# A change to a kernel

A Trainium2 kernel in Tile. Each change is traced through the code before it is run; then its result is given, and at the end why.

## The inputs

From the reference program:

~~~python
D_MODEL = 1024
BATCH = 1
SEQ = 512
DEPTH = 2
CHUNK = 64
N_MIXERS = 2
N_CONV_LAYERS = (DEPTH + 1) // 2
N_SSD_LAYERS = DEPTH // 2
N_MOD = 6
EPS = 1e-6
SC_WIDTH = 3
M_EXPAND = 2
M_D_INNER = M_EXPAND * D_MODEL
M_HEAD_DIM = 64
M_N_HEADS = M_D_INNER // M_HEAD_DIM
M_N_GROUPS = 8
M_HEADS_PER_GROUP = M_N_HEADS // M_N_GROUPS
M_D_STATE = 128
M_CONV_WIDTH = 4
M_CONV_DIM = M_D_INNER + 2 * M_N_GROUPS * M_D_STATE
M_IN_DIM = M_D_INNER + M_CONV_DIM + M_N_HEADS
SSD_CHUNK = CHUNK
D_FF = -(-8 * D_MODEL // (3 * 256)) * 256
kernel_name = "hybrid_shortconv_ssd_streaming_trunk"
_drawn_inputs = setup_inputs
def setup_inputs(seed: int = 0) -> dict:
    key = jax.random.key(seed)
    ks = jax.random.split(key, 20)
    f32 = jnp.float32
    nrm = lambda k, shape, scale: jax.random.normal(k, shape, f32) * scale
    dt_init = jnp.exp(jax.random.uniform(ks[11], (N_SSD_LAYERS, M_N_HEADS), f32,
                                         np.log(1e-3), np.log(1e-1)))
    return {
        "x": nrm(ks[0], (BATCH, SEQ, D_MODEL), 1.0),
        "c": nrm(ks[1], (BATCH, D_MODEL), 1.0),
        "ada_w": nrm(ks[2], (D_MODEL, DEPTH * N_MOD * D_MODEL), 0.5 * D_MODEL ** -0.5),
        "ada_b": nrm(ks[3], (DEPTH * N_MOD * D_MODEL,), 0.02),
        "norm_g": 1.0 + nrm(ks[4], (DEPTH, 4, D_MODEL), 0.02),
        "a_w_in": nrm(ks[5], (N_CONV_LAYERS, D_MODEL, 3 * D_MODEL), D_MODEL ** -0.5),
        "a_conv_w": nrm(ks[6], (N_CONV_LAYERS, SC_WIDTH, D_MODEL), SC_WIDTH ** -0.5),
        "a_w_out": nrm(ks[7], (N_CONV_LAYERS, D_MODEL, D_MODEL), D_MODEL ** -0.5),
        "m_w_in": nrm(ks[8], (N_SSD_LAYERS, D_MODEL, M_IN_DIM), D_MODEL ** -0.5),
        "m_conv_w": nrm(ks[9], (N_SSD_LAYERS, M_CONV_WIDTH, M_CONV_DIM), M_CONV_WIDTH ** -0.5),
        "m_conv_b": nrm(ks[10], (N_SSD_LAYERS, M_CONV_DIM), 0.02),
        "m_dt_bias": dt_init + jnp.log(-jnp.expm1(-dt_init)),
        "m_a_log": jnp.log(jax.random.uniform(ks[12], (N_SSD_LAYERS, M_N_HEADS), f32, 1.0, 16.0)),
        "m_d": 1.0 + nrm(ks[13], (N_SSD_LAYERS, M_N_HEADS), 0.1),
        "m_norm_g": 1.0 + nrm(ks[14], (N_SSD_LAYERS, M_D_INNER), 0.02),
        "m_w_out": nrm(ks[15], (N_SSD_LAYERS, M_D_INNER, D_MODEL), M_D_INNER ** -0.5),
        "f_w_in": nrm(ks[16], (DEPTH, D_MODEL, 2 * D_FF), D_MODEL ** -0.5),
        "f_w_out": nrm(ks[17], (DEPTH, D_FF, D_MODEL), D_FF ** -0.5),
    }
def setup_inputs(seed=0):
    import zlib
    import numpy as np
    out = dict(_drawn_inputs(seed))
    spreads = {}
    factors = {'norm_g': 2.715, 'm_conv_b': 8.0, 'm_d': 28.264, 'm_norm_g': 42.831}
    for name, (base, spread) in spreads.items():
        noise = np.random.default_rng([zlib.crc32(name.encode()), seed]).standard_normal(out[name].shape)
        drawn = base * np.exp(spread * noise) if base else spread * noise
        out[name] = __import__('jax').numpy.asarray(drawn.astype(out[name].dtype))
    for name, factor in factors.items():
        out[name] = (out[name] * factor).astype(out[name].dtype)
    return out
~~~

## The kernel

This version passes the check below. Parts that the changes do not touch are left out, as marked.

~~~python
from contextlib import ExitStack
import concourse.bass as bass
import concourse.tile as tile
from concourse import mybir
from concourse.masks import make_identity, make_upper_triangular
from concourse._compat import with_exitstack
F32 = mybir.dt.float32
F32R = mybir.dt.float32r
AF = mybir.ActivationFunctionType
ALU = mybir.AluOpType
AX = mybir.AxisListType
PSUM = bass.MemoryType.PSUM
DRAM = bass.MemoryType.DRAM
P = 128
T = 512
D = 1024
KD = D // P
DFF = 2816
NF = DFF // P
DIN = 2048
NH = 32
# ... lines 22 to 26 left out
HALVES = (slice(0, 256), slice(256, 512))
FULL = slice(0, 512)
MUL, ADD, SUB = ALU.mult, ALU.add, ALU.subtract
NS = 16
# ... lines 31 to 39 left out
):
    nc = tc.nc
    dma = nc.sync.dma_start
# ... lines 43 to 50 left out
    hp = ctx.enter_context(tc.tile_pool(name="hp", bufs=1))
    def mm_ps(name):
        return ps.tile([P, T], F32, tag="mm", name=name, bufs=4)
    def aux_ps(name, shape=(P, T)):
# ... lines 55 to 70 left out
    csil = consts.tile([P, KD], F32, name="csil")
# ... lines 72 to 79 left out
    def turned(rws, cls, n):
        pt = aux_ps("ptr")
        pe.transpose(pt[:, :n], rws[:n, :], ident[:n, :n])
        dve.tensor_copy(cls, pt[:, :n])
    def other_vectors(stage):
# ... lines 85 to 90 left out
        yield
        dve.tensor_copy(d_rows, d16.unsqueeze(2).to_broadcast([16, 2, HD]))
        yield
# ... lines 94 to 97 left out
        yield
# ... lines 99 to 102 left out
    def ada_madd(acc, w, k):
        if k == 0:
            dve.tensor_scalar(acc, w, csil[:, 0:1], None, MUL)
        else:
            dve.scalar_tensor_tensor(acc, w, csil[:, k:k + 1], acc, MUL, ADD)
    ada_p = []
    def make_four(four):
        pool.tensor_tensor(four[:, 0:64], ident[:, 0:64], ident[:, 64:128], ADD)
        pool.tensor_tensor(four[:, 64:96], four[:, 0:32], four[:, 32:64], ADD)
        for c0 in (0, 32, 96):
            pool.tensor_copy(four[:, c0:c0 + 32], four[:, 64:96])
    def ada_fold(acc, dst):
        dve.tensor_reduce(dst, acc.rearrange("p (b r) -> p b r", r=32), axis=AX.X, op=ADD, apply_transpose=True)
    def ada_fin(col0, part, bank=aux_ps):
        q = col0 // P
        pt = bank("ada_ps")
        pe.matmul(pt[:, :32], four, part, start=True, stop=True)
        yield
        for b in range(4):
            r = slice(b * 32, (b + 1) * 32)
            dve.tensor_tensor(mods[r, q:q + KD], pt[r, :32].rearrange("p (q b) -> p q b", b=4)[:, :, b],
                              adab[r, q:q + KD], ADD)
        s, r = divmod(q, 24)
        kind = r // 8
        if kind == 1:
            dve.scalar_tensor_tensor(acol[:, s * 8:s * 8 + KD], mods[:, q:q + KD], 1.0, ncol(s, 0, 0, KD), ADD, MUL)
        elif kind == 2:
            dve.tensor_mul(gcol[:, s * 8:s * 8 + KD], mods[:, q:q + KD], ncol(s, 1, 0, KD))
        yield
# ... lines 132 to 135 left out
    def ada_stage(j0, n, stage):
        res = []
        for b in range(2):
            c0 = b * D + j0 * P
            parts = []
            for q in range(n):
                st = stage()
                rows = slice(q * D // n, (q + 1) * D // n)
                dma(st, ada_w[rows, c0:c0 + n * P].rearrange("(k p) f -> p k f", p=P))
                parts.append(st)
# ... lines 146 to 152 stand in the diff
        for b in range(2):
            if b and j == 0:
                yield
            n = KD // len(staged[b])
            for k in range(KD):
# ... lines 158 to 161 left out
        yield
        act.copy(acc.rearrange("p a b -> p (a b)"), pa[:, :256])
        yield
        for b in range(2):
            pe.transpose(pa[:, 256 + b * P:256 + (b + 1) * P], acc[:, b, :], ident)
        yield
        sums = small(2)
        dve.tensor_reduce(sums, pa[:, 256:512].rearrange("p (b g r) -> p b g r", b=2, r=32)[:, :, :, 0],
                          axis=AX.X, op=ADD)
        dve.tensor_add(m2, sums, b2)
        dve.scalar_tensor_tensor(acol[:, j:j + 1], mods[:, 8 + j:9 + j], 1.0, ncol(0, 0, j), ADD, MUL)
        yield
    def split_w(src, dst, nk):
        act.copy(dst[:, 0, :nk, :], src)
        dve.tensor_tensor(dst[:, 1, :nk, :], src, dst[:, 0, :nk, :].bitcast(F32), SUB)
    def load_w(srcs, nk=KD, k0=0, later=None):
        st = wst_p.tile([P, 8, 256], F32, tag="wst", name="wst")
        o = 0
        for m, c0, n in srcs:
            dma(st[:, :nk, o:o + n], m[k0 * P:(k0 + nk) * P, c0:c0 + n].rearrange("(k p) f -> p k f", p=P))
            o += n
        res = []
        for b in range(o // P):
# ... lines 185 to 188 left out
            else:
                later.append((lambda sw=sw, w=w: act.copy(w[:, 0, :nk, :], sw),
                              lambda sw=sw, w=w: dve.tensor_tensor(w[:, 1, :nk, :], sw,
                                                                   w[:, 0, :nk, :].bitcast(F32), SUB)))
            res.append(w)
        return res
    def load_wo(m, hf, k0, nk, later=None, stage=None):
        src = m[k0 * P:(k0 + nk) * P, hf * T:(hf + 1) * T].rearrange("(k p) f -> p k f", p=P)
        if stage is None:
            st = wst_p.tile([P, 4, T], F32, tag="wst", name="wsto")
            dma(st[:, :nk, :], src)
        res = []
        for k in range(0, nk, 2):
# ... lines 202 to 204 left out
            else:
                sk = stage()
                dma(sk, src[:, k:k + 2, :])
# ... lines 208 to 211 left out
            res += [(k0 + k, w, 0), (k0 + k + 1, w, 1)]
        return res
    def load_lead(srcs, tile4, later=None):
        st = wst_p.tile([P, 8, 256], F32, tag="wst", name="wst")
        o = 0
        for m, c0, n in srcs:
            dma(st[:, :, o:o + n], m[:, c0:c0 + n].rearrange("(k p) f -> p k f", p=P))
# ... lines 219 to 223 left out
        for b in range(o // P):
            parts = [tile4([P, 2, 4, P], F32R, "whl4") for _ in range(2)]
            for i, w in enumerate(parts):
# ... lines 227 to 299 left out
""".split()
    LATE = 3
    def out_begin(s, w, get_act, K, gg, xn_tile, first, lead, after, stage=None, ys=None, held=None):
        ys = [None, None] if ys is None else ys
        held = {} if held is None else held
        mk = (mm_ps, aux_ps) if first == "mm" else (aux_ps, mm_ps)
        def mm_tiles(hf, ks, tiles, get=get_act):
# ... lines 307 to 329 left out
        class Boundary:
# ... lines 331 to 423 left out
            def lo(self, hi, j):
# ... lines 425 to 438 left out
            def run(self, step):
# ... lines 440 to 442 left out
                do = getattr(self, kind + ("_" if kind in ("yg", "xn", "u") else ""))
# ... lines 444 to 464 left out
        for part in (first, second):
# ... lines 466 to 471 left out
    class Units:
        FACTORS = {"P1": ("X", 0, "A"), "P2": ("X", 4, "B"), "P3": ("S", 0, "C"), "P4": ("Z", 4, "A"),
# ... lines 474 to 479 left out
        def cols(self, u, f, kh=None):
            c0 = u % 2 * DFF + (4 + u // 2 * 2 + f) * P
# ... lines 482 to 516 left out
        def moving(self, q, k, hl):
            if q in ("P1", "P2"):
                return self.h[k + (4 if q == "P2" else 0)][:, hl, HALVES[0]]
            if q == "P3":
                return self.h[4 + k][:, hl, HALVES[1]]
            i = ("P5", "P6", "P7", "P4").index(q)
            return self.tq[i // 2][:, i % 2, hl, k, :]
        def product(self, u, q):
            kind, k0, r = self.FACTORS[q]
            if q in self.FIRST:
                self.banks[r, u] = (aux_ps if r == "B" else mm_ps)(f"s{r}")
            dst, w = self.banks[r, u][:, HALVES[0]], self.wts[kind, u]
            for k in range(4):
                for i, (wl, al) in enumerate(((0, 0), (0, 1), (1, 0))):
                    pe.matmul(dst, w[:, wl, k0 + k, :], self.moving(q, k, al), skip_group_check=True,
# ... lines 532 to 536 left out
        def keep(self, u, r, f, part):
            act.copy(self.out_of(u, f)[:, part], self.banks[r, u][:, HALVES[0]])
        def c11(self, u):
            o, lo = self.out_of(u, 0), HALVES[0]
            dve.tensor_add(o[:, lo], self.banks["B", u][:, lo], o[:, lo])
        def c12(self, u):
            o, f, (lo, hi) = self.out_of(u, 0), 4 + u // 2 * 2, HALVES
            dve.tensor_add(o[:, hi], self.banks["C", u][:, lo], o[:, hi])
# ... lines 545 to 549 left out
        def c22(self, u):
            o, (lo, hi) = self.out_of(u, 1), HALVES
            dve.scalar_tensor_tensor(o[:, hi], self.banks["A", u][:, lo], -1.0, o[:, hi], MUL, SUB)
            if u % 2 == 0:
                act.activation(o[:, hi], o[:, hi], AF.Silu)
        def c21(self, u):
            o, f, lo = self.out_of(u, 1), 5 + u // 2 * 2, HALVES[0]
            act.activation(o[:, lo], self.banks["A", u][:, lo], AF.Copy if u % 2 else AF.Silu, scale=-1.0)
# ... lines 558 to 562 left out
    class Values:
        def __init__(self, h, tq, va, vb):
            self.h, self.tq, self.va, self.vb = h, tq, va, vb
            self.half = [slice(2 * b, 2 * b + 2) for b in range(2)]
        def value(self, j):
            dst = self.va[:, j, :] if j < 4 else self.vb[j // 2 - 2][:, j % 2, :]
# ... lines 569 to 571 left out
        def hi(self, i, src, ks=slice(0, 4), sign=1.0):
            act.activation(self.dst(i, ks)[0], src, AF.Copy, scale=sign)
        def lo(self, i, src, ks=slice(0, 4), sign=1.0):
            hi, lo = self.dst(i, ks)
            if sign == 1.0:
                dve.tensor_tensor(lo, src, hi.bitcast(F32), SUB)
            else:
                dve.scalar_tensor_tensor(lo, src, sign, hi.bitcast(F32), MUL, SUB)
        def first(self):
            va, (lo, hi) = self.va, HALVES
            dve.tensor_tensor(va[:, :, lo], va[:, :, lo], va[:, :, hi], SUB)
        def sums(self, b):
# ... lines 584 to 589 stand in the diff
            self.hi(3, vb[:, :, lo], k)
            self.lo(3, vb[:, :, lo], k)
    def whole():
# ... lines 593 to 601 stand in the diff
        sums_p, first_p = ExitStack(), ExitStack()
        gx = ph.enter_context(tc.tile_pool(name="gx", bufs=1, side="right", reuse_waits="tile"))
# ... lines 604 to 609 stand in the diff
        def gg_tile():
            return gx.tile([P, D], F32, tag="gg", name="gg", bufs=1)
        def tile4(shape, dtype, name):
# ... lines 613 to 620 left out
        ss = tmp.tile([P, 4], F32, tag="ss4", name="ss", bufs=1)
        xn = [hp.tile([P, D], F32, tag=f"h{4 + t}", name=f"xn{t}") for t in range(4)]
        lead_src = {}
        xf2s = ([ada_p[0].tile([P, 2, T], F32, tag="ada", name="xf") for _ in range(3)]
                + [gx.tile([P, 2, T], F32, tag="gg", name="xf", bufs=1)])
        def lead_load(kp, step=2):
            st = lead_src[kp] = wst_p.tile([P, 2, 768], F32, tag="wst", name="wst_l")
            for k in range(0, 2, step):
                yield
                for i, c0 in enumerate((D, 2 * D, 0)):
                    dma(st[:, k:k + step, i * 256:(i + 1) * 256],
                        w_in0[kp * 256 + k * P:kp * 256 + (k + step) * P, c0:c0 + 256]
                        .rearrange("(k p) f -> p k f", p=P))
            yield
# ... lines 635 to 638 left out
        def lead_split(kp, ks, q, part):
            w, src = lead[kp][q], lead_src[kp][:, ks, (slice(0, T), slice(T, 768))[q]]
            if part == 0:
                act.copy(w[:, 0, ks, :], src)
            else:
                dve.tensor_tensor(w[:, 1, ks, :], src, w[:, 0, ks, :].bitcast(F32), SUB)
        def rows_stat(t, cols, eng, acc):
            if eng is act:
                act.activation(xn[t][:, cols], xt[t][:, cols], AF.Square, accum_out=acc)
            else:
                dve.scalar_tensor_tensor(xn[t][:, cols], xt[t][:, cols], 1.0, xt[t][:, cols], MUL, MUL,
                                         accum_out=acc)
# ... lines 651 to 656 left out
        def rows_root(t, acc, bias=eps_t):
            act.activation(ss[:, t:t + 1], acc, AF.Sqrt, bias=bias, scale=1.0 / D)
# ... lines 659 to 661 left out
        def stage_cols(j0, n):
            cols = ada_stage(j0, n, lambda: actp.tile([P, 8 // n, n * P], F32, tag="a", name="ada_st0"))
            staged.extend([(q, cols) for q in range(n)])
        xf = [xf2s[j // 2][:, j % 2, :] for j in range(KD)]
# ... lines 666 to 673 left out
        def busy(dst, n):
            for _ in range(n):
                pe.matmul(dst, ident, ident, start=True, stop=True)
        def ffn_lead(i, tile4):
            w1 = f_w_in[i]
            return [lambda later=None, c0=c0: load_lead([(w1, c0, 256)], tile4, later) for c0 in (0, DFF, 256)]
        def all_of(loads):
            return lambda: [w for load in loads for w in load()]
        def ffn_after(i):
            return lambda: load_w([(f_w_in[i], DFF + 256, 256)])
        with tc.manual_schedule(engines={PE_ENGINE, mybir.EngineType.SP, mybir.EngineType.Activation,
# ... lines 685 to 691 left out
            load = lead_load(0, 1)
# ... lines 693 to 735 left out
            for j in range(KD - 1):
# ... lines 737 to 740 left out
            for j in range(KD - 1):
# ... lines 742 to 744 left out
            def acc_of(i):
                if lead_ps[i] is None:
                    lead_ps[i] = (aux_ps if i < 2 else mm_ps)("li")
                return lead_ps[i]
            def kmm(kk, i, parts):
                k = kk % 2
                w, c0 = (lead[kk // 2][0], i * P) if i < 4 else (lead[kk // 2][1], (i - 4) * P)
                for part in parts:
                    pe.matmul(acc_of(i), w[:, part // 2, k, c0:c0 + P], h[kk][:, part % 2, :],
                              start=(kk, part) == (0, 0), stop=(kk, part) == (KD - 1, 2))
            def step(name):
# ... lines 756 to 758 left out
                elif name == "q7":
                    xtr.append(aux_ps("xtr"))
# ... lines 761 to 763 left out
                    h.extend([hp.tile([P, 2, T], F32R, tag=f"h{j}", name=f"h{j}") for j in range(4, KD)])
# ... lines 765 to 790 left out
                elif name[:2] == "k0" and name[2] in "abc":
                    kmm(0, int(name[3]), ("abc".index(name[2]),))
                else:
                    kk, i = (int(q) for q in i.split("_"))
                    kmm(kk, i, (0, 1, 2))
                    if (kk, i) == (2, 5):
                        dma_s(rows[:24, 3, :], a_conv_w.rearrange("i k (r p) -> (i k r) p", p=P))
                        dma_s(dtb, m_dt_bias.rearrange("i (r p) -> (i r) p", p=1))
                    if (kk, i) == (4, 5):
# ... lines 800 to 806 stand in the diff
                return ada_steps()
            def ada_tile():
# ... lines 809 to 836 stand in the diff
                jp, kind = 2 + p // 3 * 2, (1, 2, 0)[p % 3]
                ws.extend(load_w([(w_in0, kind * D + jp * P, 256)], later=splits))
            def split(k):
# ... lines 840 to 855 left out
            def gate_b(j, psb):
# ... lines 857 to 859 left out
                acts.append(a)
                return lambda: dve.tensor_tensor(a[:, 1, :], u, a[:, 0, :].bitcast(F32), SUB)
            for name in OPENING.split():
# ... lines 863 to 869 stand in the diff
            gate_v(0, lead_ps[2])
            split(1)
            gate_v(1, lead_ps[3])
# ... lines 873 to 877 left out
            parts = out_begin(0, w_out0, lambda k: acts[k], KD, ggs, xn_tile, "aux", None,
                              ffn_after(0), ada_tile)
            for k in range(18):
# ... lines 881 to 894 left out
                elif i == 5:
                    lows.append(gate_b(jp, tiles[k - 1]))
                split(k + 2)
# ... lines 898 to 904 stand in the diff
                    next(vectors)
                if k in (7, 8, 13, 14):
                    next(fins[k // 13])
# ... lines 908 to 915 left out
            gate_b(KD - 1, tiles[17])()
# ... lines 917 to 919 left out
            next(fins[2])
# ... lines 921 to 923 left out
            next(fins[2])
            ops = next(parts[1])
            lead, todo = ffn_lead(0, tile4), [[] for _ in range(5)]
            ws0 = lead[0](todo[0])
            tail = [load_wo(w_out0, 0, KD - 2, 2, todo[3], ada_tile)]
            ws0 += lead[1](todo[1])
            tail.append(load_wo(w_out0, 1, KD - 4, 4, todo[4], ada_tile))
# ... lines 931 to 936 left out
        ffp = ph.enter_context(tc.tile_pool(name="ffp", bufs=1, reuse_waits="tile"))
        st_p = ExitStack()
        sa = st_p.enter_context(tc.tile_pool(name="sa", bufs=1, reuse_waits="tile"))
        s_first = [ffp.tile([P, 2, 4, P], F32R, tag="ffx", name="wss")]
        tq = [ffp.tile([P, 2, 2, 4, 256], F32R, tag="ffa", name="tq0")]
        s_first.append(ffp.tile([P, 2, 4, P], F32R, tag="ffy", name="wss"))
        tq.append(sa.tile([P, 2, 2, 4, 256], F32R, tag="wxa", name="tq1"))
        sums_w = sa.tile([P, 2, 2, 4, P], F32, tag="wxb", name="sg")
        s1t = sa.tile([P, NS // 2, 256], F32, tag="s1t", name="s1t")
        raw = [sa.tile([P, 4, T], F32, tag=f"raw{q}", name=f"raw{q}") for q in (3, 2, 1, 0)][::-1]
# ... lines 947 to 959 left out
        def xn_lead():
            xn = xns.pop(0)
            return xn[:, 0, :], xn[:, 1, :]
        ssd_lead = [lambda later, srcs=srcs: load_lead([(wm_in, c0, n) for c0, n in srcs], tile4l, later)
# ... lines 964 to 968 left out
        ys, held, bank = [[None] * 4, [None] * 4], {}, {}
        def load_pair(p):
            ws.extend(load_w([(f_w_in[0], p % 2 * DFF + (4 + p // 2 * 2) * P, 256)], later=splits))
# ... lines 972 to 974 left out
        def a_(name, p, n=1):
            if name == "s1":
                return s1t[:, p:p + n, :]
            q, o = divmod(2 * p, 4)
            v = raw[q][:, o:o + 2 * n, :].rearrange("p (i c) t -> p i c t", c=2)
            return v[:, :, int(name[2]) - 1, HALVES[int(name[1]) - 1]]
# ... lines 981 to 1005 left out
        def sums(n):
            for _ in range(n):
                have = len(fins)
                next(madds, None)
                if len(fins) > have:
                    todo.append(ada_end(have))
# ... lines 1012 to 1037 left out
        at = {item: q for q, item in enumerate(seq)}
# ... lines 1039 to 1042 left out
        def plain_load(hf, k0, src):
            dma(src, w2[k0 * P:(k0 + 2) * P, hf * T:(hf + 1) * T].rearrange("(k p) f -> p k f", p=P))
            return src
        def w_prep(item):
# ... lines 1047 to 1050 left out
            (i, p), _ = tiles_s[item[1]]
# ... lines 1052 to 1056 left out
            for sl, src in todo_w:
                act.copy(w[:, 0, sl, :], src)
                dve.tensor_tensor(w[:, 1, sl, :], src, w[:, 0, sl, :].bitcast(F32), SUB)
        def a_prep(item):
# ... lines 1061 to 1063 left out
            (i, p), _ = tiles_s[item[1]]
            src = a_(PRODUCTS[i][2], p, 2)
            act.copy(a[:, 0], src)
            dve.tensor_tensor(a[:, 1], src, a[:, 0].bitcast(F32), SUB)
            if i == 0:
                dve.tensor_tensor(a_("a11", p, 2), a_("s1", p, 2), a_("a11", p, 2), SUB)
            elif i == 1:
                dve.tensor_add(a_("a12", p, 2), a_("a12", p, 2), a_("a11", p, 2))
        def product(item):
            for sub in range(2):
                for q, (i, p) in enumerate(tiles_s[item[1]]):
                    r = PRODUCTS[i][0]
                    if (r, sub) not in bank:
                        bank[r, sub] = (aux_ps if r in "AB" else mm_ps)(f"c{r}")
# ... lines 1078 to 1083 left out
                    for k, (wl, al) in enumerate(((0, 0), (1, 0), (0, 1))):
                        pe.matmul(bank[r, sub], a[:, al, q, tk], w[:, wl, q, :], start=first and k == 0,
                                  stop=False, skip_group_check=True)
        def behind(q):
            for t in range(2):
# ... lines 1089 to 1094 left out
                elif q == at["s", 5 * per - 1]:
                    dve.tensor_tensor(held[1, t], held[1, t], bank["A", t], SUB)
# ... lines 1097 to 1099 left out
            for p in range(n_s):
# ... lines 1101 to 1104 left out
                if q == 9 + p:
                    dve.tensor_tensor(b_("b11", p), b_("b22", p), b_("b11", p), SUB)
        with tc.manual_schedule(engines={PE_ENGINE, mybir.EngineType.SP, mybir.EngineType.Activation,
                                         mybir.EngineType.DVE, mybir.EngineType.Pool}):
            part_of = Units(f_w_in[0], h, tq, sums_w, s_tile, lambda f: raw[f // 4][:, f % 4, :], gates,
                            raw_done, UN1)
# ... lines 1111 to 1118 stand in the diff
                vs.value(j)
            vs.first()
            vs.hi(0, va[:, :, lo_])
            rest(2)
            vs.value(4)
            vs.value(5)
            vs.lo(0, va[:, :, lo_])
            rest(1)
            vs.value(6)
            vs.value(7)
            for b in range(2):
                vs.sums(b)
            gate(1, lead_ps[1])
            rest(3)
            for b, k in enumerate(vs.half):
                vs.hi(1, vs.vb[b][:, :, hi_], k, -1.0)
                vs.lo(1, vs.vb[b][:, :, hi_], k, -1.0)
            rest(4)
            gate(2, lead_ps[4])
            vs.hi(2, va[:, :, hi_])
            vs.lo(2, va[:, :, hi_])
# ... lines 1140 to 1142 left out
            rest(5)
            gate(3, lead_ps[5])
            acc = [in_chunk(more[0], h)]
# ... lines 1146 to 1158 stand in the diff
            un, fu, pp = part_of, 4 + UN1, UN1 + 2
            for u in range(UN1):
                v = u - 1
# ... lines 1162 to 1165 left out
                    more_n = load_w([(f_w_in[0], (fu + 1) * P, P), (f_w_in[0], DFF + fu * P, P)], later=splits)
                for step in todo:
                    next(step, None)
# ... lines 1169 to 1176 stand in the diff
                    un.product(v, "P7")
                un.keep(u, "A", 0, lo_)
                un.product(u, "P5")
                if u:
                    un.c22(v)
                low_parts(1)
                un.product(u, "P2")
                un.keep(u, "C", 1, hi_)
# ... lines 1185 to 1191 stand in the diff
                    un.sum_s(u + 1)
                un.product(u, "P6")
                if u:
# ... lines 1195 to 1199 left out
                else:
                    un.split_y(u + 1)
                un.product(u, "P3")
# ... lines 1203 to 1209 stand in the diff
            un.c12(u)
            for op in splits[3]:
# ... lines 1212 to 1225 stand in the diff
            for op in splits[5]:
                op()
            up(fu, tiles[2])
            sums(2)
            tiles.append(in_chunk(more_n[2], h))
# ... lines 1231 to 1237 stand in the diff
            tiles = {2 + 2 * UN1 + 3: tiles[3]}
            last = 2 * NF - 7
            k0 = 2 + 2 * UN1 + 4
            ws = {k0 + i: w for i, w in enumerate(ws[2:])}
            splits = {k0 + i: op for i, op in enumerate(splits[5:])}
# ... lines 1243 to 1248 left out
            for k in range(k0, last + 1):
                if k % 2 == 0 and k + 4 <= last:
                    load_pair_at(k + 4)
                if k in (k0, k0 + 4, k0 + 8):
                    x_load((k - k0) // 4)
# ... lines 1254 to 1260 left out
                    gate(4 + 2 * q + j, tiles[k - 1])
                else:
                    up(2 + 2 * q + j, tiles[k - 1])
# ... lines 1264 to 1270 stand in the diff
                    assert next(madds, 0) == 0 and not ada_sets and not quarters
                    sums_p.close()
                    ph.enter_context(tc.tile_pool(name="gap", bufs=1, side="right", reuse_waits="tile")).tile(
                        [P, 216], F32, tag="gap", name="gap")
                    ao_p.append(ph.enter_context(tc.tile_pool(name="aop", bufs=3, side="right", reuse_waits="tile")))
                    ao_p[0].tile([P, 2, 2, 256], F32R, tag="ao", name="ao")
                    gotp = ph.enter_context(tc.tile_pool(name="gotp", bufs=1, side="right", reuse_waits="tile"))
# ... lines 1278 to 1286 left out
            rows_g = put_gates(2, mm_ps)
# ... lines 1288 to 1296 left out
            def tail_split(i):
                hf, k0 = tails[i]
                w = whl_p.tile([P, 2, 2, T], F32R, tag="whl", name="whlo")
                split_w(plain[hf, k0], w, 2)
                tail_w[hf] += [(k0 + kk, w, kk) for kk in range(2)]
            for q, item in enumerate(seq):
# ... lines 1303 to 1310 left out
                if q == 13:
                    plain[1, NS] = plain_load(1, NS, flat_half(s1t, 0))
                    plain[0, NS] = plain_load(0, NS, flat_half(s1t, 1))
# ... lines 1314 to 1319 left out
                if q == 27:
                    st_p.close()
                    lead_p.append(ph.enter_context(tc.tile_pool(name="leadp", bufs=16, reuse_waits="tile")))
                    xns += [tile4l([P, 2, T], F32, "xn") for _ in range(4)]
                    for load in ssd_lead[:2]:
                        leads += load(lead_ops)
                    for xn, (hf, k0) in zip(xns, tails):
                        plain[hf, k0] = plain_load(hf, k0, xn)
# ... lines 1328 to 1347 left out
    with ExitStack() as ph:
        core = ExitStack()
        yp = ph.enter_context(tc.tile_pool(name="yp", bufs=16, reuse_waits="tile"))
        ysp = ph.enter_context(tc.tile_pool(name="ysp", bufs=5, reuse_waits="tile"))
        sp = core.enter_context(tc.tile_pool(name="sp", bufs=1, reuse_waits="tile"))
# ... lines 1353 to 1360 left out
        def st1(name, bufs=1, shape=(P, T)):
            return sp.tile(list(shape), F32, name=name, tag=name, bufs=bufs)
        def dt_raw(psd):
            raw = t2("raw")[:NH, :]
# ... lines 1365 to 1433 left out
        class Group:
# ... lines 1435 to 1564 left out
            def split_sq(self):
                self.sqs = ysp.tile([P, 2, T], F32R, tag="ys", name="sqs")
                hi, lo = self.sqs[:, 0, :], self.sqs[:, 1, :]
                act.copy(hi, self.accg)
                dve.tensor_tensor(lo, self.accg, hi.bitcast(F32), SUB)
            def sums(self):
                self.ssg = aux_ps("ssg")
                if self.g == NG - 1:
                    pe.matmul(self.ssg, ones, self.accg, start=True, stop=True)
                else:
                    for i in range(2):
                        pe.matmul(self.ssg, ones_r, self.sqs[:, i, :], start=i == 0, stop=i == 1)
# ... lines 1577 to 1603 left out
        with tc.manual_schedule(engines={PE_ENGINE, mybir.EngineType.Activation, mybir.EngineType.DVE}):
# ... lines 1605 to 1608 left out
            raw = dt_raw(lead_ps[0])
# ... lines 1610 to 1768 left out
        with tc.manual_schedule(engines={PE_ENGINE}):
            next(parts[1])
            core.close()
            bp.append(ph.enter_context(tc.tile_pool(name="bp", bufs=13, reuse_waits="tile")))
            gg2.append(make_gg(2, lambda: tile4b([P, D], F32, "gg")))
            begun = out_finish(parts)
    with ExitStack() as ph:
        fo = ph.enter_context(tc.tile_pool(name="fo", bufs=3, reuse_waits="tile"))
        fb = ph.enter_context(tc.tile_pool(name="fb", bufs=1, reuse_waits="tile"))
        h, lead_ps, rest, more = begun
        w1, w2 = f_w_in[1], f_w_out[1]
        NP = NF // 2
# ... lines 1781 to 1783 left out
        raw = fb.tile([P, NF, T], F32, tag="raw", name="raw")
        s1t = fb.tile([P, NP, 256], F32, tag="s1t", name="s1t")
# ... lines 1786 to 1828 left out
        def up(f, pst):
            dve.tensor_mul(raw[:, f, :], pst, gates[f])
            raw_done(f)
        UN = 16
        part_of = Units(w1, h, tq, sums_w, lambda u: fo.tile([P, 2, 4, P], F32R, tag="ao", name="wss"),
                        lambda f: raw[:, f, :], gates, raw_done, UN)
# ... lines 1835 to 1847 left out
        def w_prep(n):
            w = whl_p.tile([P, 2, 2, T], F32R, tag="whl", name="whlo")
            part = parts[n]
            us = {unit_of[p] for _, p in part}
            if len(us) == 1 and len(part) == 2:
                todo = [(slice(0, 2), b_(us.pop(), PRODUCTS[part[0][0]][1]))]
            else:
                todo = [(slice(q, q + 1), b_(unit_of[p], PRODUCTS[i][1])[:, units[unit_of[p]].index(p):][:, :1])
                        for q, (i, p) in enumerate(part)]
            for sl, srcw in todo:
                act.copy(w[:, 0, sl, :], srcw)
                dve.tensor_tensor(w[:, 1, sl, :], srcw, w[:, 0, sl, :].bitcast(F32), SUB)
            w_of[n] = w
        def a_prep(n):
            a = fo.tile([P, 2, 2, 256], F32R, tag="ao", name="ao")
            part = parts[n]
            if len(part) == 2 and part[0][0] == part[1][0] and part[1][1] == part[0][1] + 1:
                todo = [(slice(0, 2), part[0], 2)]
            else:
                todo = [(slice(q, q + 1), st, 1) for q, st in enumerate(part)]
            for sl, (i, p), m in todo:
                srca = a_(PRODUCTS[i][2], p, m)
                act.copy(a[:, 0, sl, :], srca)
                dve.tensor_tensor(a[:, 1, sl, :], srca, a[:, 0, sl, :].bitcast(F32), SUB)
            for _, (i, p), m in todo:
                if i == 0:
                    dve.tensor_tensor(a_("a11", p, m), a_("s1", p, m), a_("a11", p, m), SUB)
# ... lines 1875 to 1878 left out
        def products(tiles):
            for sub in range(2):
                for n in tiles:
                    for q, (i, p) in enumerate(parts[n]):
                        r = PRODUCTS[i][0]
                        if r not in bank:
                            bank[r] = [(mm_ps if r == "C" else aux_ps)(f"c{r}{t}") for t in range(2)]
# ... lines 1886 to 1888 left out
                        for k, (hl, al) in enumerate(((0, 0), (1, 0), (0, 1))):
                            pe.matmul(bank[r][sub], a[:, al, q, tk], w[:, hl, q, :],
                                      start=first and k == 0, stop=last and k == 2, skip_group_check=True)
        with tc.manual_schedule(engines={PE_ENGINE, mybir.EngineType.SP, mybir.EngineType.Activation,
# ... lines 1893 to 1895 left out
            def t3(p):
                i = unit_of[p]
                q = units[i].index(p)
                dve.tensor_tensor(b_(i, "b11", q), b_(i, "b22", q), b_(i, "b11", q), SUB)
            def t2_(i):
                add_(b_(i, "b22"), b_(i, "b12"))
            def t4(i):
                add_(b_(i, "b21"), b_(i, "b22"))
# ... lines 1904 to 1932 stand in the diff
            value, t_four, (LO, HI) = vs.value, vs.four, HALVES
            rest(0)
            gate(0, lead_ps[0])
            for j in range(4):
                value(j)
            vs.first()
            vs.hi(0, va[:, :, LO])
# ... lines 1940 to 1942 left out
            vs.lo(0, va[:, :, LO])
# ... lines 1944 to 1946 left out
            for b, k in enumerate(vs.half):
                vs.sums(b)
                vs.hi(1, vb[b][:, :, HI], k, -1.0)
            gate(1, lead_ps[1])
            vs.hi(2, va[:, :, HI])
            rest(3)
            for b, k in enumerate(vs.half):
                vs.lo(1, vb[b][:, :, HI], k, -1.0)
            vs.lo(2, va[:, :, HI])
# ... lines 1956 to 1962 left out
            acc = in_chunk(more[0], h)
# ... lines 1964 to 1969 left out
            up(2, acc)
            t_four(0)
            late = gate_late()
            for u in range(UN):
# ... lines 1974 to 1977 left out
                elif last:
                    tail = []
                    n12 = load_w([(w1, 21 * P, P), (w1, DFF + 20 * P, P)], later=tail)
# ... lines 1981 to 1986 stand in the diff
                split_x(u + 1)
                if u:
                    product(v, "P7")
# ... lines 1990 to 1994 left out
                product(u, "P2")
                keep(u, "C", 1, HI)
# ... lines 1997 to 2003 stand in the diff
                    sum_s(u + 1)
                product(u, "P6")
# ... lines 2006 to 2053 left out
            ht = [hp.tile([P, 1, D], F32, tag=f"h{j}", name=f"w2h{j}") for j in range(KD)]
            for i in range(5, len(units)):
                rows_of[i] = (ht[2 * (i - 5)], ht[2 * (i - 5) + 1])
            late = range(5, len(units))
            for i in late:
# ... lines 2059 to 2061 left out
            for i in late:
                w2_load(i, "b21")
            for i in (1, 3, 4, *late):
# ... lines 2065 to 2070 left out
            st = [{"s2": small(2), "s1": small(1), "b1": small(1)} for _ in range(4)]
# ... lines 2072 to 2075 left out
            def square(t, part, src):
                act.activation(spare["junk"], src, AF.Square, accum_out=st[t]["s2"][:, part:part + 1])
# ... lines 2078 to 2185 left out
~~~

## The check

Each version is built for the chip and then run in the instruction-level simulator with its race detector on. The run must end, and the outputs must be finite and agree with the reference within bounds. A version can fail by a data race, a semaphore race, a deadlock, NaN or inf, wrong values, a read of memory that it has not written, or a refusal by the build. The simulator fills memory that was never written with NaN and refuses most reads of bytes that still belong to an earlier tile. Tile gives a tile its slot at its first write; tiles of one tag take their slots in the order in which the code first writes them, while other ready work may be reordered; a deadlock over slots is found when the kernel is built. The race detector takes semaphore waits and drains, with what follows from them, as order. Queue order serves between TensorE's matmuls and transposes, except in the row-tile case below; on another engine it does not order a compute instruction's write after an earlier compute instruction's read, whatever the distance. It also counts as data races, when nothing orders them, two engines on one PSUM bank and 32-partition quadrant, reads included; two matmuls from different row tiles of one tiling mode into one bank and quadrant; and two Pool instructions in which different Q7 cores both read or both write the same 16 partitions, the cores being counted from each operand's start partition. A wait on an engine's compute instruction covers its earlier compute instructions. Most reads of SBUF or PSUM bytes last written under another tensor's name are refused, padding included.

## Change 1, to the kernel above

~~~diff
--- before.py
+++ after.py
@@ -146,7 +146,7 @@
             res.append(parts)
         return res
     def ada_first(j, i, staged, cpad):
-        acc = ada_p[0].tile([P, 2, P], F32, tag="acc", name="ada0", bufs=2)
+        acc = ada_acc[:, j % 2 * 256:j % 2 * 256 + 256].rearrange("p (a b) -> p a b", b=P)
         m2 = mods[:, 0:16].rearrange("p (a b) -> p a b", b=8)[:, :, j]
         b2 = adab[:, 0:16].rearrange("p (a b) -> p a b", b=8)[:, :, j]
         pa = aux_ps("ada_pe")
@@ -584,6 +584,13 @@
             va, vb, k, (lo, hi) = self.va, self.vb[b], self.half[b], HALVES
             dve.tensor_tensor(va[:, k, hi], vb[:, :, hi], va[:, k, hi], SUB)
             dve.tensor_add(vb[:, :, hi], vb[:, :, hi], va[:, k, lo])
+        def fours(self):
+            lo, hi = HALVES
+            for vb in self.vb:
+                dve.tensor_tensor(vb[:, :, lo], vb[:, :, hi], vb[:, :, lo], SUB)
+            for do in (self.hi, self.lo):
+                for vb, k in zip(self.vb, self.half):
+                    do(3, vb[:, :, lo], k)
         def four(self, b):
             vb, k, (lo, hi) = self.vb[b], self.half[b], HALVES
             dve.tensor_tensor(vb[:, :, lo], vb[:, :, hi], vb[:, :, lo], SUB)
@@ -593,9 +600,7 @@
         return whl_p.tile([P, 2, 8, P], F32R, tag="whl", name="whl")
     def flat2(ap):
         return ap.rearrange("p k f -> p (k f)")
-    ada_sets = []
-    for q0 in (16, 0 + 24, 8 + 24, 16 + 24, 48, 56, 64, 72, 80):
-        ada_sets += [q0 * P, q0 * P + 512]
+    ada_sets = [q0 * P for q0 in (16, 24, 32, 40, 48, 56, 64, 72, 80)]
     w_in0, w_out0 = a_w_in[0], a_w_out[0]
     wm_in, wm_out = m_w_in[0], m_w_out[0]
     with ExitStack() as ph:
@@ -604,6 +609,7 @@
         ada_p.append(sums_p.enter_context(tc.tile_pool(name="adap", bufs=3, side="right", reuse_waits="tile")))
         actp = first_p.enter_context(tc.tile_pool(name="actp", bufs=22, reuse_waits="tile"))
         four = gx.tile([P, P], F32, tag="four", name="four", bufs=1)
+        ada_acc = ada_p[0].tile([P, D], F32, tag="acc", name="ada_acc", bufs=1)
         make_four(four)
         def act_tile(name):
             return actp.tile([P, 2, T], F32R, tag="a", name=name)
@@ -800,7 +806,7 @@
                         turned(rows[:24, 3, :], acw, 24)
             quarters, ada_st, fins = [], [], []
             def ada_begin(n):
-                quarters.extend((c0, kh) for c0 in ada_sets[:n] for kh in range(4))
+                quarters.extend((c0, k) for c0 in ada_sets[:n] for k in range(KD))
                 del ada_sets[:n]
                 for _ in range(3):
                     ada_load()
@@ -809,28 +815,20 @@
                 return ada_p[0].tile([P, 2, 512], F32, tag="ada", name="ada_st")
             def ada_load():
                 if quarters:
-                    c0, kh = quarters.pop(0)
+                    c0, k = quarters.pop(0)
                     st = ada_tile()
-                    dma(st, ada_w[kh * 256:(kh + 1) * 256, c0:c0 + 512].rearrange("(k p) f -> p k f", p=P))
-                    ada_st.append((c0, kh, st))
+                    dma(st.rearrange("p a b -> p (a b)"), ada_w[k * P:(k + 1) * P, c0:c0 + D])
+                    ada_st.append((c0, k, st))
             def ada_steps():
-                n = 0
                 while ada_st:
-                    c0, kh, st = ada_st.pop(0)
-                    if kh == 0:
-                        acc = ada_p[0].tile([P, 512], F32, tag="acc", name="ada_acc", bufs=2)
-                        if n % 2 == 0:
-                            part = gx.tile([P, 32], F32, tag="fold", name="fold", bufs=2)
-                    for k in range(2):
-                        ada_madd(acc, st[:, k, :], kh * 2 + k)
-                        if k:
-                            ada_load()
-                            if kh == 3:
-                                ada_fold(acc, part[:, n % 2 * 16:n % 2 * 16 + 16])
-                                if n % 2:
-                                    fins.append(ada_fin(c0 - 512, part, mm_ps if len(fins) == 2 else aux_ps))
-                                n += 1
-                        yield
+                    c0, k, st = ada_st.pop(0)
+                    ada_madd(ada_acc, st.rearrange("p a b -> p (a b)"), k)
+                    ada_load()
+                    if k == KD - 1:
+                        part = gx.tile([P, 32], F32, tag="fold", name="fold", bufs=2)
+                        ada_fold(ada_acc, part)
+                        fins.append(ada_fin(c0, part, mm_ps if len(fins) == 2 else aux_ps))
+                    yield
             splits, ws, acts, us, ggs = [], [], [], {}, []
             t0 = {}
             def load_pair(p):
@@ -863,7 +861,7 @@
                 step(name)
             for p in range(2):
                 load_pair(p)
-            madds = ada_begin(6)
+            madds = ada_begin(3)
             gate_c(0, lead_ps[0])
             split(0)
             gate_c(1, lead_ps[1])
@@ -898,7 +896,7 @@
                 for low in lows:
                     low()
                 lows = []
-                for _ in range((3, 4, 3, 2, 2, 2)[i]):
+                for _ in range((2, 2, 1, 1, 1, 1)[i]):
                     next(madds)
                 if k == 6:
                     vectors = other_vectors(actp.tile([P, 8, P], F32, tag="a", name="rows2"))
@@ -1111,8 +1109,8 @@
             va = wst_p.tile([P, 4, T], F32, tag="wst", name="va")
             vs = Values(h, tq, va, [raw[1][:, 2 * b:2 * b + 2, :] for b in range(2)])
             lo_, hi_ = HALVES
+            madds = ada_begin(6)
             part_of.fetch(0)
-            madds = ada_begin(12)
             rest(0)
             gate(0, lead_ps[0])
             for j in range(4):
@@ -1146,13 +1144,11 @@
             up(0, lead_ps[2])
             part_of.split_y(0)
             up(1, lead_ps[3])
-            sums(1)
             acc.append(in_chunk(more[1], h))
             part_of.sum_s(0)
             part_of.split_s(0)
+            vs.fours()
             up(2, acc[0])
-            vs.four(0)
-            sums(2)
             finish = out_begin(1, w2, lambda k: acts[k], NF, ggs, xn_lead, "aux", None,
                                lambda: load_w([(wm_in, P, P)]), ys=ys, held=held)[2]
             plain_tiles = finish(())
@@ -1169,8 +1165,8 @@
                 un.product(u, "P1")
                 if u:
                     un.c12(v)
+                    sums(1)
                 else:
-                    vs.four(1)
                     up(3, acc[1])
                 un.split_x(u + 1)
                 if u:
@@ -1185,7 +1181,6 @@
                 if u:
                     un.product(v, "P4")
                 un.c11(u)
-                sums(1)
                 un.split_z(u)
                 if not end:
                     un.sum_y(u + 1)
@@ -1203,7 +1198,6 @@
                 un.keep(u, "A", 0, hi_)
                 if not end:
                     un.split_s(u + 1)
-                sums(1)
             u = UN1 - 1
             load_pair(pp)
             tiles = [in_chunk(un.wts["X", UN1], h)]
@@ -1212,14 +1206,14 @@
                 op()
             un.product(u, "P7")
             gate(fu, tiles[0])
-            sums(2)
+            sums(1)
             tiles.append(in_chunk(more_n[0], h))
             un.c22(u)
             for op in splits[4]:
                 op()
             un.product(u, "P4")
             gate(fu + 1, tiles[1])
-            sums(3)
+            sums(2)
             load_pair(pp + 1)
             tiles.append(in_chunk(more_n[1], h))
             un.c21(u)
@@ -1231,7 +1225,7 @@
             for op in splits[6]:
                 op()
             low_parts(1)
-            sums(4)
+            sums(2)
             wx01 = sa.tile([P, 2, 2, 2, T], F32, tag="wxa", name="w2x")
             wx += [wx01[:, 0], wx01[:, 1], sa.tile([P, 2, 2, T], F32, tag="wxb", name="w2x")]
             low_parts()
@@ -1264,7 +1258,7 @@
                 for op in splits.get(k + 2, ()):
                     op()
                 low_parts()
-                sums(3 if j == 3 else 4)
+                sums(3 if k == k0 + 6 else 2)
                 if k == 2 * NF - 12:
                     ggs.append(make_gg(1, gg_tile))
                 if k == last - 1:
@@ -1904,29 +1898,23 @@
             va = wst_p.tile([P, 4, T], F32, tag="wst", name="va")
             vb = [fo.tile([P, 2, T], F32, tag="ao", name="vb") for _ in range(2)]
             fetch(0)
-            four = s1t[:, 8, 0:P]
+            four = s1t[:, 6, 0:P]
             make_four(four)
             def gate_late():
-                st = [raw[:, 18 + 2 * b:20 + 2 * b, :] for b in range(2)]
-                acc = s1t[:, 9:11, :].rearrange("p a b -> p (a b)")
-                part = s1t[:, 8, P:P + 32]
-                quarter = [(n, kh) for n in range(2) for kh in range(4)]
-                def load(i):
-                    if i < len(quarter):
-                        n, kh = quarter[i]
-                        c0 = 88 * P + n * T
-                        dma(st[i % 2], ada_w[kh * 256:(kh + 1) * 256, c0:c0 + T].rearrange("(k p) f -> p k f", p=P))
+                st = [raw[:, 18 + 2 * b:20 + 2 * b, :].rearrange("p a b -> p (a b)") for b in range(2)]
+                acc = s1t[:, 7:11, :].rearrange("p a b -> p (a b)")
+                part = s1t[:, 6, P:P + 32]
+                def load(k):
+                    if k < KD:
+                        dma(st[k % 2], ada_w[k * P:(k + 1) * P, 88 * P:96 * P])
                 load(0)
-                yield
                 load(1)
-                for i, (n, kh) in enumerate(quarter):
+                for k in range(KD):
+                    ada_madd(acc, st[k % 2], k)
+                    load(k + 2)
+                    if k == KD - 1:
+                        ada_fold(acc, part)
                     yield
-                    for k in range(2):
-                        ada_madd(acc, st[i % 2][:, k, :], kh * 2 + k)
-                    load(i + 2)
-                    if kh == 3:
-                        ada_fold(acc, part[:, n * 16:n * 16 + 16])
-                yield
                 yield from ada_fin(88 * P, part)
                 yield from put_gates(3)
             vs = Values(h, tq, va, vb)
@@ -1981,6 +1969,7 @@
                 product(u, "P1")
                 if u:
                     c12(v)
+                    next(late, None)
                 else:
                     t_four(1)
                     up(3, acc2)
@@ -1997,7 +1986,6 @@
                 if u:
                     product(v, "P4")
                 c11(u)
-                next(late, None)
                 split_z(u)
                 if not last:
                     sum_y(u + 1)
~~~

### Trace

1. Hunks in order.
- `ada_first`: `acc` becomes a 256-column half of `ada_acc`, chosen by `j % 2`.
- `Values.fours`: a new method doing `four` for both halves of `vb`.
- `ada_sets`: nine 1024-column sets instead of eighteen of 512.
- `ada_acc`: tag `acc`, [P, 1024] F32, one buffer.
- `ada_begin`, `ada_load`, `ada_steps`: one 128-row block of 1024 columns per step; `part` allocated at the fold.
- `ada_begin(3)`, and per-`i` counts (2,2,1,1,1,1).
- FFN 0: `ada_begin(6)` ahead of `part_of.fetch(0)`, `vs.fours()` before `up(2, ...)`, fewer `sums`.
- FFN 1: `four`, `part`, `acc` move to rows 6 to 10 of `s1t`; `gate_late` has fewer steps; `next(late, None)` moves behind `c12(v)`, only for u >= 1.

2. Space of the tag `acc`. Before: max(512, 256) columns x 4 B x 2 = 4096 B. After: 1024 x 4 x 1 = 4096 B. The tag `ada` keeps three tiles of 4 KiB. The pool is unchanged in size, and the later `gap` and `aop` pools stand where they stood.

3. `ada_first` on a shared tile. `ada_acc` is bound in the enclosing function before any generator runs. `act.copy(acc.rearrange("p a b -> p (a b)"), pa[:, :256])` writes 256 columns of the half, and the transposes read `acc[:, b, :]`: the same bytes. Could j+2 overwrite j's half before j's transposes are traced? The old tag had two buffers, and j+2's first write had to wait for a slot; in the one shared tile it rests on the order in which the code traces the copy and the transposes. The OPENING order is left out; nothing printed shows an overlap.
The first `ada_madd` with k = 0 overwrites all 1024 columns. It comes in the `for k in range(18)` loop, after OPENING. `gate_c(0, lead_ps[0])` needs every `h`, hence every `acol` from `ada_first`, before that. Tile tracks the PE read against the DVE write within the tile.

4. Loading and summing. `dma(st.rearrange("p a b -> p (a b)"), ada_w[k * P:(k + 1) * P, c0:c0 + D])` has shape [128, 1024] on both sides. The scalar is `csil[:, k:k + 1]`, rows k·128 + p; the old index `kh * 2 + k` named the same rows. At k = 0 the accumulator is written whole, so no unwritten byte is read. Three loads lead and each step issues one more after its `ada_madd`; the reused `ada` slot waits on a madd traced earlier, so SP cannot close a cycle. The next set's k = 0 write follows the fold's read on DVE, a WAR inside one tile, which Tile tracks.

5. The fold. `acc.rearrange("p (b r) -> p b r", r=32)` gives 32 blocks for 1024 columns, and `part` is [P, 32]. Entry b sums columns 32b + p%32 over one quadrant's partitions. `four` adds the quadrants; `ada_fin` reads `"p (q b) -> p q b", b=4`, that is column 128q + 32b + i, q = 0..7. The old halves put blocks 0-15 and 16-31 in the same places. `ada_fin(c0, ...)` gets the set's first column, which was `c0 - 512` from the second half. The Trainium skill states no length limit for a transposing reduce; its VectorE page says the transpose works in 32x32 blocks, and 1024 columns are whole blocks.

6. Counts in the conv layer. Three sets x 8 = 24 yields. Per six k: 2+2+1+1+1+1 = 8, over 18 k: 24. `next(madds)` without a default never runs past the end. Set 0 ends at step 8, k = 5, and `fins[0]` is called at k = 7. Set 1 ends at step 16, k = 11, before `fins[1]` at 13. Set 2 ends at 24, k = 17, before `next(fins[2])`. The third fold takes the slot of `part` 0, whose matmul came at k = 7.

7. The assertion in FFN 0: `assert next(madds, 0) == 0 and not ada_sets and not quarters`. Are 48 steps taken by k = last - 1 = 36? `ada_sets`: 3 + 6 = 9, emptied. The sum over printed lines: UN1 - 1 in the unit loop, then 1 + 2 + 2 + 2 = 7, then 2 per k from k0 = 6 + 2·UN1 to 36 (31 - 2·UN1 trips), plus 1. Total 69 - 3·UN1, so UN1 up to 7 serves.
UN1 itself is left out. The old version needed 96 from 3 + 2·UN1 + 11 plus at most 4 x (31 - 2·UN1), which is 138 - 6·UN1, so the passing code bounds UN1 at 7. `u // 2 * 2` with `fu = 4 + UN1` makes it even: at most 6. Then the new total is at least 51. With 6: 12 before the loop, 24 at k = 23, 27 at k = 24, 49 at k = 35. The generator is exhausted at k = 36, and the assertion holds.
Consumers: set q0 = 40, needed by `make_gg(1, gg_tile)` at k = 32, is summed at step 8, before the loop. Set 64, needed by `put_gates(2, mm_ps)`, ends by k = 27. The running of `todo` is partly left out.

8. `vs.fours()`. It reads `vb` hi after both `vs.sums(b)` and writes `vb` lo, then `hi(3, ...)`, `lo(3, ...)`: the operations of `four`. Argument order `do(3, vb[:, :, lo], k)` fits `(i, src, ks)`. `vb` lies in `raw[1]`, chunks 4 to 7; unit 1's first write, `un.keep(u, "A", 0, lo_)`, is traced later, so running earlier only widens the margin. ACT needs DVE's difference and DVE's `lo` needs ACT's `hi`, each traced before its reader; no cycle.

9. `s1t` in FFN 1, the place most exposed. Rows 6 and 7 are now scratch, and they also hold the sums of pairs 6 and 7. Pair p = 2 + u // 2 comes from units 2(p-2) and 2(p-2)+1: pair 6 from u = 8, 9; pair 7 from 10, 11. Steps of `late`: u = 1 does both loads and k = 0; u = 2 does k = 1; u = 5 does k = 4; u = 8 does k = 7 and the fold, the last read of rows 7-10. At u = 9 the matmul reads `four` and `part` in row 6. Is row 6 written as a sum by then? Chunks 12 and 13 are finished by `c12(9)`, `c22(9)`, `c21(9)`, which run as `v` work from iteration 10. `c11(9)` runs in iteration 9 but behind `next(late, None)`, and adds only into `out_of`. So the sum of pair 6 follows the matmul in trace order, and Tile makes that write wait on PE's read. The body of `raw_done` is left out.

10. Staging in FFN 1: `raw[:, 18:22]`, last read at u = 8, while chunk 18 starts with u = 14. `load(k + 2)` writes `st[k % 2]` right after the madd that read it. `four` covers 128 columns and `part` columns 128-159 of row 6: disjoint. `make_four` keeps all Pool operands at start partition 0, so each core stays on its own partitions.

11. PSUM. `ada_fin` now allocates from the aux banks after `c12`, at u = 9. Printed units take only `sB` from that tag, with A and C from `mm`, so a free aux bank is there. Late needs 8 + 2 steps plus `put_gates`, with 15 calls against the earlier 16 for 12 plus the same; the tail gains room.

12. Weighing. No fault was found. The riskiest new access is the scratch in row 6 of `s1t`, closed by `next(late, None)` standing behind `c12(v)` at u = 9, an iteration before chunks 12 and 13 are complete. The step total of 51 against 48 is the second tight place, closed by the bound on UN1. The forecast is a pass, with residual doubt over left-out users of rows 6 and 7 and the wider transposing reduce.

Verdict before the run: it passes the check (chance of passing: 86 in 100).

### Result

The version passed the check.

## Why change 1 passed

A near version deadlocked:

~~~text
DeadlockException: Deadlock detected!
Tile ada_st_1519 (needed by I-1520, InstDMACopy from kernel.py::207) is waiting for a slot of tag 'ada' of pool 'adap' (bufs=3); all of that tag's slots are held by ada_st_1364, ada_st_1412, ada_st_1446.
If the tiles on a line above must be live at the same time, raise bufs= for their tag or give some of them another tag.
  line 2169, in kernel: with _tile.TileContext(nc) as tc:
~~~

From that version to this one:

~~~diff
--- before.py
+++ after.py
@@ -862,5 +862,5 @@
             for p in range(2):
                 load_pair(p)
-            madds = ada_begin(6)
+            madds = ada_begin(3)
             gate_c(0, lead_ps[0])
             split(0)
~~~

The change could most easily have broken at tag `ada`, bufs=3, which several users share. Three of the `xf` tiles take it early on; later `ada_load` takes its blocks through `ada_tile`, and `load_wo(..., ada_tile)` takes staging tiles from it too.

The line that keeps it right is `madds = ada_begin(3)`. It queues 3 x 8 = 24 blocks, and the counts (2,2,1,1,1,1) over 18 trips give 24 steps. Three loads lead, so `quarters` is empty after step 21, and step 24 reads the last block. No unread block then holds a slot.

With `ada_begin(6)` there are 48 blocks. After 24 steps 27 are loaded and 24 read, so three unread tiles hold all the slots, their `ada_madd` calls not traced until FFN 0's `ada_begin(6)` makes a new generator over the same `ada_st` list, behind the tail's `load_wo(..., ada_tile)`.

The message shows this: `ada_st_1519`, needed by a DMA at kernel.py::207, waits while three `ada_st` tiles hold the tag. Counting from the omitted-line marks, 207 is `dma(sk, src[:, k:k + 2, :])` in `load_wo`. Which `load_wo` call it was is not printed; likely the tail load or the one in `out_begin`.

The rule is the message's: a tag's tiles must fit its bufs, or one must be released first.

On a chip. No chip run of this version is shown, and a pass in the simulator leaves that open.

The trace in hindsight. The forecast was right. Step 6 decided it: 24 yields against 24 steps. But it used the counts only to show that `next(madds)` does not run past the end and that each set is folded before its `fins` call; that an unfinished generator would keep all three `ada` slots went unsaid. Step 4's "so SP cannot close a cycle" covers only `ada_load`'s own reuse and leaves out `load_wo`, which draws on the same tag. Step 12 ranked `s1t` row 6 and the 51 against 48 above this.

No step's conclusion is false here. Steps 1 and 3 misname one thing: 256 of the 1024 columns of `ada_acc` are a quarter, not a half, which changes nothing in the argument. Steps 3, 7 and 9 rest partly on left-out lines (`OPENING`, `todo`, `raw_done`), and step 7 takes UN1 as even by inference. The pass settles, for the checker, the doubts about `s1t` rows 6 and 7 and the 1024-column transposing reduce.

To carry over. When the number of blocks in a prefetching generator or its steps per loop changes, check that the steps drain it completely, and count the slots that its unread loads hold against every other user of the same tag.
